# A change to a kernel

A Trainium2 kernel in raw Bass. Each change is traced through the code before it is run; then its result is given, and at the end why.

## The inputs

From the reference program:

~~~python
D_MODEL = 1024
BATCH = 1
SEQ = 128
DEPTH = 2
DEC_BATCH = 1
DEC_SEQ = 256
PAST_LEN = 128
GRID_W = 64
N_MIXERS = 2
N_A_LAYERS = (DEPTH + 1) // 2
N_B_LAYERS = DEPTH // 2
A_HEAD_DIM = 64
A_HEADS = D_MODEL // A_HEAD_DIM
A_KV_HEADS = 4
B_HEAD_DIM = 64
B_HEADS = D_MODEL // (2 * B_HEAD_DIM)
N_EXPERTS = 16
N_GROUPS = 4
EXPERTS_PER_GROUP = N_EXPERTS // N_GROUPS
TOP_K = 2
D_EXPERT = 512
N_MOD = 6
ROPE_THETA = 10000.0
Q_BLOCK = 128
EPS = 1e-6
kernel_name = 'hybrid_diffusion_gqa_diffattn_grouped_moe_step'
_drawn_inputs = setup_inputs
def setup_inputs(seed: int = 0) -> dict:
    key = jax.random.key(seed)
    ks = jax.random.split(key, 32)
    f32 = jnp.float32
    nrm = lambda k, shape, s: jax.random.normal(k, shape, f32) * s
    D = D_MODEL
    return {
        'x_prompt': nrm(ks[0], (BATCH, SEQ, D), 1.0),
        'x_sample': nrm(ks[1], (DEC_BATCH, DEC_SEQ, D), 1.0),
        'cache_k_a': nrm(ks[2], (DEC_BATCH, N_A_LAYERS, PAST_LEN, A_KV_HEADS, A_HEAD_DIM), 1.0),
        'cache_v_a': nrm(ks[3], (DEC_BATCH, N_A_LAYERS, PAST_LEN, A_KV_HEADS, A_HEAD_DIM), 1.0),
        'cache_k_b': nrm(ks[4], (DEC_BATCH, N_B_LAYERS, PAST_LEN, B_HEADS, 2, B_HEAD_DIM), 1.0),
        'cache_v_b': nrm(ks[5], (DEC_BATCH, N_B_LAYERS, PAST_LEN, B_HEADS, 2 * B_HEAD_DIM), 1.0),
        'c': nrm(ks[6], (DEC_BATCH, D), 1.0),
        'c_ctx': nrm(ks[7], (D,), 1.0),
        'w_mod': nrm(ks[8], (DEPTH, D, N_MOD * D), 0.5 * D ** -0.5),
        'b_mod': nrm(ks[9], (DEPTH, N_MOD * D), 0.02),
        'g_attn': 1.0 + nrm(ks[10], (DEPTH, D), 0.02),
        'g_ffn': 1.0 + nrm(ks[11], (DEPTH, D), 0.02),
        'w_qkv_a': nrm(ks[12], (N_A_LAYERS, D, (A_HEADS + 2 * A_KV_HEADS) * A_HEAD_DIM), D ** -0.5),
        'w_o_a': nrm(ks[13], (N_A_LAYERS, A_HEADS * A_HEAD_DIM, D), (A_HEADS * A_HEAD_DIM) ** -0.5),
        'g_q_a': 1.0 + nrm(ks[14], (N_A_LAYERS, A_HEAD_DIM), 0.02),
        'g_k_a': 1.0 + nrm(ks[15], (N_A_LAYERS, A_HEAD_DIM), 0.02),
        'w_qkv_b': nrm(ks[16], (N_B_LAYERS, D, 3 * D), D ** -0.5),
        'w_o_b': nrm(ks[17], (N_B_LAYERS, D, D), D ** -0.5),
        'lam_q1': nrm(ks[18], (N_B_LAYERS, B_HEAD_DIM), 0.1),
        'lam_k1': nrm(ks[19], (N_B_LAYERS, B_HEAD_DIM), 0.1),
        'lam_q2': nrm(ks[20], (N_B_LAYERS, B_HEAD_DIM), 0.1),
        'lam_k2': nrm(ks[21], (N_B_LAYERS, B_HEAD_DIM), 0.1),
        'g_sub_b': 1.0 + nrm(ks[22], (N_B_LAYERS, 2 * B_HEAD_DIM), 0.02),
        'w_router': nrm(ks[23], (D, N_EXPERTS), D ** -0.5),
        'b_router': nrm(ks[24], (N_EXPERTS,), 0.01),
        'w_gate': nrm(ks[25], (DEPTH, N_EXPERTS, D, D_EXPERT), D ** -0.5),
        'w_up': nrm(ks[26], (DEPTH, N_EXPERTS, D, D_EXPERT), D ** -0.5),
        'w_down': nrm(ks[27], (DEPTH, N_EXPERTS, D_EXPERT, D), D_EXPERT ** -0.5),
        'g_final': 1.0 + nrm(ks[28], (D,), 0.02),
    }
def setup_inputs(seed=0):
    import zlib
    import numpy as np
    out = dict(_drawn_inputs(seed))
    spreads = {}
    factors = {'g_attn': 2.943,
     'g_q_a': 8.0,
     'g_k_a': 3.014,
     'lam_q2': 2.893,
     'lam_k2': 2.685,
     'g_sub_b': 25.651,
     'g_final': 7.495,
     'cache_k_a': 8.0,
     'cache_v_a': 8.0,
     'cache_k_b': 8.0,
     'cache_v_b': 8.0}
    for name, (base, spread) in spreads.items():
        noise = np.random.default_rng([zlib.crc32(name.encode()), seed]).standard_normal(out[name].shape)
        drawn = base * np.exp(spread * noise) if base else spread * noise
        out[name] = __import__('jax').numpy.asarray(drawn.astype(out[name].dtype))
    for name, factor in factors.items():
        out[name] = (out[name] * factor).astype(out[name].dtype)
    return out
~~~

## The kernel

This version passes the check below. Parts that the changes do not touch are left out, as marked.

~~~python
from contextlib import ExitStack
import numpy as np
import concourse.bass as bass
from concourse import mybir
F32 = mybir.dt.float32
I32 = mybir.dt.int32
ALU = mybir.AluOpType
ACT = mybir.ActivationFunctionType
X = mybir.AxisListType.X
P = 128
D = 1024
NT = 3
KC = D // P
# ... lines 14 to 16 left out
CAP = 64
# ... lines 18 to 26 left out
C_ID, C_UP, C_ONE = 0, 128, 256
C_COS, C_SIN = 384, 512
C_REVE, C_REVG, C_THR, C_IOTA = 640, 656, 660, 665
C_TOK = C_IOTA + CAP
# ... lines 31 to 45 left out
def chunks(w):
    d, n = w.shape[-2:]
    w = w.reshape(w.shape[:-2] + (P, d // P, n // 512, 512))
    return np.ascontiguousarray(np.moveaxis(w, -2, -4)).reshape(w.shape[:-4] + (n // 512, P, d // P * 512))
def chunks_kp(w):
    d, n = w.shape[-2:]
    w = w.reshape(w.shape[:-2] + (d // P, P, n // 512, 512))
    return np.ascontiguousarray(np.moveaxis(np.moveaxis(w, -4, -3), -2, -4)).reshape(w.shape[:-4] + (n // 512, P, d // P * 512))
def params(i):
    c = shape_constants()
    def cols(v):
        return np.moveaxis(v.reshape(v.shape[:-1] + (8, P)), -1, 0).reshape(P, -1)
    c[:, C_G:C_B] = cols(i["g_attn"])
    c[:, C_B:C_QK] = cols(i["b_mod"].reshape(2, N_MOD, D)[:, 0:2])
    c[:, C_QK:C_SUB] = np.concatenate([i["g_q_a"][0], i["g_k_a"][0]])
    c[:, C_SUB:C_LAM] = i["g_sub_b"][0]
    c[:, C_WR:C_BR] = np.moveaxis(i["w_router"].reshape(8, P, E), 0, 1).reshape(P, 8 * E)
    c[:, C_BR:C_G2] = i["b_router"]
    c[:, C_G2:C_B2] = cols(i["g_ffn"])
    c[:, C_B2:C_BEFORE] = cols(i["b_mod"].reshape(2, N_MOD, D)[:, 3:5])
    return c
def shape_constants():
    c = np.zeros((P, C_N), np.float32)
    c[:, C_ID:C_ID + P] = np.eye(P)
    c[:, C_UP:C_UP + P] = np.triu(np.ones((P, P)))
    c[:, C_ONE:C_ONE + P] = 1.0
    inv = np.power(np.float32(10000.0), -np.arange(0, 32, 2, dtype=np.float32) / np.float32(32))
    for t in range(2):
        tok = np.arange(P) + P * t
        row = (tok // GRID_W).astype(np.float32)[:, None] * inv
        col = (tok % GRID_W).astype(np.float32)[:, None] * inv
        c[:, C_COS + 64 * t:C_COS + 64 * (t + 1)] = np.concatenate([np.cos(row)] * 2 + [np.cos(col)] * 2, 1)
        c[:, C_SIN + 64 * t:C_SIN + 64 * (t + 1)] = np.concatenate(
            [-np.sin(row), np.sin(row), -np.sin(col), np.sin(col)], 1)
    c[:, C_REVE:C_REVE + E] = E - np.arange(E)
    c[:, C_REVG:C_REVG + NG] = NG - np.arange(NG)
    c[:, C_THR:C_THR + 5] = CAP * np.arange(1, 6)
    c[:, C_IOTA:C_IOTA + CAP] = np.arange(1, CAP + 1)
    c[:, C_BEFORE:C_BEFORE + 16] = np.tril(np.ones((4, 4)), -1).reshape(-1)
    c[:, [C_WIDE + e for e in WIDE]] = 1.0
    c[:, C_KEY:C_KEY + E] = np.where(np.arange(E) < DEEP, 1e5 - 1e4 * np.arange(E), E - 1 - np.arange(E))
    c[:, C_RANK:C_RANK + E] = RANK_AT
    c[:, C_TOK:C_TOK + NT] = np.arange(P)[:, None] + P * np.arange(NT) - NO_ROW
    return c
def hybrid_step_kernel(nc, t_):
    with ExitStack() as ctx:
# ... lines 92 to 94 left out
        def S(name):
            if name not in sems:
                sems[name] = ctx.enter_context(nc.semaphore(name))
            return sems[name]
# ... lines 99 to 105 stand in the diff
                     more_stored=1, hot_scaled=1, w_turned=1, wT_ready=1, joined=3, ld_y0=32, ld_y1=32,
                     ld_y2=32, y_scaled=3, h_stored=48, idx_main=E // 2 - 1, idx_ready=E // 2 - 1,
                     x_rows=16 * (E // 2 - 1))
# ... lines 109 to 113 left out
        def at(name, l, n):
            if name.endswith("_more"):
                return tile_sem(name, l), n
            return S(name), n + (FIRST[name] if l == 1 else 0)
        mod_d = nc.dram_tensor("mod_scratch", [2, 2, N_MOD * D], F32, kind="Internal").ap()
        h_d = nc.dram_tensor("h_scratch", [NT * P, D], F32, kind="Internal").ap()
        y_d = nc.dram_tensor("y_scratch", [TILES * CAP, D], F32, kind="Internal").ap()
        ring = sb("ring", [P, NSLOT, SLOT])
        x = sb("x", [P, NT, D])
        gate_bc = sb("gate_bc", [P, 2, D])
        gate_ffn = sb("gate_ffn", [P, 2, D])
# ... lines 125 to 136 left out
        rsm = sb("rsm", [P, 4, 2])
# ... lines 138 to 145 left out
        PS = ctx.enter_context(nc.psum_tensor("PS", [P, 8, 512], F32))
# ... lines 147 to 159 left out
        ident = cf[:, C_ID:C_ID + P]
# ... lines 161 to 171 left out
        oT = r3.rearrange("p (k n) -> p k n", k=KC)
        v = work[:, W_V:W_V + 4096].rearrange("p (t n) -> p t n", t=4)
        kc = gate_bc[:, 0, :]
        kT = work[:, W_KT:W_KT + 4096].rearrange("p (k n) -> p k n", k=KC)
# ... lines 176 to 182 stand in the diff
        tmp1 = work[:, W_P:W_P + 1024]
        tmp2 = work[:, W_P + 1024:W_P + 2048]
        hperm = r1.rearrange("p (t n) -> p t n", t=NT)
# ... lines 186 to 190 left out
        xTp = gate_flat[:, 0:1024].rearrange("p (k n) -> p k n", k=KC)
        sg = gate_flat[:, 1024:1536].rearrange("p (b n) -> p b n", b=2)
        hE = gate_flat[:, 1536:2048].rearrange("p (b n) -> p b n", b=2)
# ... lines 194 to 201 left out
        wT = [xTx.rearrange("p k n -> p (k n)")[:, 0:NT * P], modsb[:].rearrange("p a b -> p (a b)")[:, D:D + NT * P]]
        JOIN = (2, 4, 6)
        gate_join = work[:, W_S + 3136:W_S + 4160].rearrange("p (v n) -> p v n", v=2)
        ygate = [[ys[:, 0, :], ys[:, 1, :]], [ys[:, 2, :], modsb[:].rearrange("p a b -> p (a b)")[:, 0:512]]]
        gfin = ring[:, 3, 0:D]
        xrow = modsb[:].rearrange("p a b -> p (a b)")[:, 0:D]
        xro = modsb[:].rearrange("p a b -> p (a b)")[:, D:D + 512]
# ... lines 209 to 260 left out
        def _(sp):
            freed = [None] * NSLOT
            def load(kind, l, j):
# ... lines 264 to 267 left out
                src = {"mod": t_["w_mod"][l], "qkv": wqkv[l], "wo": wo[l]}[kind]
                if (kind, l, j) == ("qkv", 0, 0):
                    sp.dma_start(ring[:, s, 0:2048], src[j][:, 0:2048]).then_inc(w_ready[s], 16)
                    return
                sp.dma_start(ring[:, s, :], src[j]).then_inc(w_ready[s], 16)
            def part(l, i, m, half, before, e=None):
                w = (t_["w_gate"], t_["w_up"], t_["w_down"])[m]
                src = w[l, i:i + 1] if e is None else w[l, bass.ds(e, 1)]
# ... lines 276 to 278 left out
                sp.dma_start(to, src.rearrange("a p n -> (a p) n")[:, 2048 * half:2048 * (half + 1)]).then_inc(sem, 16)
# ... lines 280 to 327 left out
        def _(pool):
# ... lines 329 to 331 left out
            pool.memset(zero, 0.0).then_inc(S("cs_zero"), 1)
# ... lines 333 to 340 left out
            def row_bc(dst, l, vec, m, sem):
                pool.dma_start(dst, bc(mod_d[l, vec, m * D:(m + 1) * D])).then_inc(S(sem), 16)
# ... lines 343 to 348 left out
            def states(l):
                n = 256 if l == 0 else 1024
                pool.wait_ge(*at("qkv_copied", l, 9 if l == 0 else 18))
                pool.dma_start(t_[f"state_v{l}"], v[:, 0, 0:n]).then_inc(S("state_out"), 16)
                if l == 0:
                    pool.wait_ge(*at("qk_ready", 0, 1))
                pool.dma_start(t_[f"state_k{l}"], k_[:, 0, 0:n]).then_inc(S("state_out"), 16)
            def ffn_rows(l):
                pool.wait_ge(*at("o_done", l, 24))
                for vec in range(2):
                    row_bc(gate_bc[:, vec, :], l, vec, 2, "ld_gate_attn")
                pool.dma_start(gbc, bc(t_["g_ffn"][l])).then_inc(S("ld_rows"), 16)
                for vec in range(2):
                    row_bc(sbc[:, vec, 0, :], l, vec, 3, "ld_rows")
                    row_bc(sbc[:, vec, 1, :], l, vec, 4, "ld_rows")
# ... lines 364 to 376 left out
            def moe_dmas(l):
                pool.wait_ge(*at("h_stored", l, 48))
                for pair in range(1, E // 2):
                    gather_x(l, pair)
                    if pair == 1:
                        for vec in range(2):
                            row_bc(gate_ffn[:, vec, :], l, vec, 5, "ld_gate_ffn")
# ... lines 384 to 392 left out
                                                bass.IndirectOffsetOnAxis(ap=rti[:, NT * k + t:NT * k + t + 1], axis=0),
                                                bounds_check=TILES * CAP - 1, oob_is_err=False).then_inc(S(f"ld_y{t}"), 16)
                if l == 1:
# ... lines 396 to 403 stand in the diff
            pool.wait_ge(*at("mod_stored", 0, 32))
            pool.wait_ge(S("y_cleared"), 16)
            ffn_rows(0)
# ... lines 407 to 410 left out
            states(1)
# ... lines 412 to 416 left out
            for t in range(NT):
                pool.wait_ge(S("y_ready"), t + 1)
                dst = t_["y_prompt"] if t == 0 else t_["y_sample"][P * (t - 1):P * t, :]
                pool.dma_start(dst, yk[0][:, t, :]).then_inc(S("y_out"), 16)
            pool.wait_ge(S("y_out"), 16 * NT)
        steps = [(t, pr) for t in range(NT) for pr in range(8)]
# ... lines 423 to 427 left out
        def pT_bank(l, i, m):
            return 4 + m if l == 0 else 4 + i % 2
        def blocks_of(t):
            return [0] if t == 0 else [1, 2, 3]
        def kcols(t):
            return slice(0, P) if t == 0 else slice(P, 4 * P)
        QK_BANK = (1, 3, 5, 6)
# ... lines 435 to 445 left out
        def _(pe):
# ... lines 447 to 450 left out
            def mod_slot(l, j):
# ... lines 452 to 456 left out
                for k in range(KC):
                    for g in range(4):
                        mm = pe.matmul(PS[32 * g:32 * g + 32, 7, 0:P], cs[:, k, :],
                                       ring[:, s, 512 * k + P * g:512 * k + P * (g + 1)], start=(k == 0), stop=(k == KC - 1))
                mm.then_inc(S("mod_ps"), 1)
# ... lines 462 to 475 left out
            def first_projection():
                s = slot_ready("qkv", 0, 0)
                for half in range(2):
                    if half:
                        pe.wait_ge(w_second[s], 16)
                    for t in range(NT):
                        pe.wait_ge(*at("hT_act" if half else "hT_dve", 0, t + 1))
                        for k in range(4 * half, 4 * half + 4):
                            if t == 2 and k == 2:
                                turn_cols(0, 6, (1, 3))
                            mm = pe.matmul(PS[:, 2 * t, :], hT[:, k, P * t:P * (t + 1)], ring[:, s, 512 * k:512 * (k + 1)],
                                           start=(k == 0), stop=(k == KC - 1))
                        if half:
                            mm.then_inc(S("qkv_done"), 1)
# ... lines 490 to 495 left out
            def add_rows(l, t):
                pe.wait_ge(*at("r_ready", l, t + 1))
                for g in range(2):
                    mm = pe.matmul(PS[:, JOIN[t] + g, :], ident, yk[0][:, t, 512 * g:512 * (g + 1)], start=False, stop=t > 0)
                if t:
                    mm.then_inc(S("joined"), 1)
            def project(l, kind, nslots, lhs, ready, within=None, first=0):
                for j in range(first, nslots):
                    s = slot_ready(kind, l, j)
                    for t in range(NT):
# ... lines 506 to 510 left out
                        for k in range(KC):
                            if within:
                                within(j, t, k)
                            mm = pe.matmul(PS[:, 2 * t, :], lhs[:, k, P * t:P * (t + 1)], ring[:, s, 512 * k:512 * (k + 1)],
                                           start=(k == 0), stop=(k == KC - 1))
                        mm.then_inc(S(f"{kind}_done"), 1)
# ... lines 517 to 530 left out
            def qk_transposes(l):
# ... lines 532 to 534 left out
                for n, (what, b, a, cnt) in enumerate(qk_groups(l)):
# ... lines 536 to 543 left out
                    for c in range(cnt):
                        i = a + c
                        if what == "k":
                            src = kc[:, P * i:P * (i + 1)] if b == 3 else k_[:, b, P * i:P * (i + 1)]
                        else:
                            src = q[:, b, P * i:P * (i + 1)]
                        tr = pe.transpose(PS[:, QK_BANK[n % 4], P * c:P * (c + 1)], src, ident)
                    tr.then_inc(S("qk_turned"), 1)
            def scores(l, i):
                t, pr = steps[i]
                nk = P * len(blocks_of(t))
# ... lines 555 to 561 left out
                for m in range(2):
                    mm = pe.matmul(PS[:, 2 * (i % 2) + m, 0:nk], qT[64 * m:64 * m + 64, pr, P * t:P * (t + 1)],
                                   kT[64 * m:64 * m + 64, pr // 4 if l == 0 else pr, kcols(t)], start=True, stop=True)
                mm.then_inc(S("s_done"), 1)
            def turn_p(l, i):
                t, pr = steps[i]
                pe.wait_ge(*(at("p_ready", 0, i + 1) if l == 0 else (S("a_ready"), i + 1)))
                if l == 0 and i:
                    pe.wait_ge(*at("pT_act", l, i))
# ... lines 571 to 576 stand in the diff
                tr.then_inc(S("p_turned"), 1)
# ... lines 578 to 596 stand in the diff
                for i in range(n + 3):
                    if i < n:
                        scores(l, i)
# ... lines 600 to 602 left out
                        mod_slot(*MOD_WITHIN[l][i])
                    if i >= 3:
                        times_v(l, i - 3)
# ... lines 606 to 617 stand in the diff
                    pe.wait_ge(*at("oT_act", l, t + 1))
                return f
            def turn_ffn(l):
                pe.wait_ge(*at("mod_sb", l, 12))
                for i in range(4):
                    tr = pe.transpose(PS[:, 7, P * i:P * (i + 1)], modsb[:, 6 + i, :], ident)
# ... lines 624 to 628 left out
            def x_turn(l, t, sides):
                B = (1, 3) if t % 2 == 0 else (5, 7)
                for half in sides:
                    pe.wait_ge(*at("x_attn", l, NT * half + t + 1))
# ... lines 633 to 636 left out
                    for c in range(4):
                        tr = pe.transpose(PS[:, B[half], P * c:P * (c + 1)],
                                          x[:, t, P * (4 * half + c):P * (4 * half + c + 1)], ident)
                    tr.then_inc(S("hr_turned"), 1)
            def logits(l, t, sides=(0, 1)):
                if t == 0:
                    pe.wait_ge(S("cols_ready"), 3 * l + 3)
                for half in sides:
                    pe.wait_ge(*at("hr_dve" if half else "hr_act", l, t + 1))
                    for k in range(4 * half, 4 * half + 4):
                        mm = pe.matmul(PS[:, 6, E * t:E * (t + 1)], hTr[:, t % 2, half, P * (k % 4):P * (k % 4 + 1)],
                                       w2[:, min(t, 1), k, :], start=(k == 0), stop=(k == KC - 1))
                    if half:
                        mm.then_inc(S("logits"), 1)
# ... lines 651 to 661 left out
            def stay_busy(n):
                for i in range(n):
                    pe.matmul(PS[:, 5, :], ident, x[:, 0, 512 * (i % 2):512 * (i % 2 + 1)], start=True, stop=True)
            def ranks(l):
# ... lines 666 to 669 left out
                for t in range(NT):
                    mm = pe.matmul(PS[:, 4, 0:16], ones, R(16 * t, 16), start=(t == 0), stop=(t == NT - 1))
                mm.then_inc(S("ranks"), 1)
            def experts(l):
# ... lines 674 to 677 left out
                def pick_first():
                    pe.wait_ge(*at("one_hot_main", l, 1))
                    pe.wait_ge(*at("h_ready", l, NT))
                    for k in range(KC):
                        for t in range(NT):
                            mm = pe.matmul(PS[:, 0 if k < 4 else 6, P * (k % 4):P * (k % 4 + 1)], hperm[:, t, P * k:P * (k + 1)],
                                           hotp[:, t, :], start=(t == 0), stop=(t == NT - 1))
                        if k % 4 == 3:
                            mm.then_inc(S("pick_one"), 1)
                def index_pair(pair):
# ... lines 688 to 691 left out
                    for t in range(NT):
                        mm = pe.matmul(PS[:, 6, 0:1], hot[:, t, :], cf[:, C_TOK + t:C_TOK + t + 1],
                                       start=(t == 0), stop=(t == NT - 1))
                    mm.then_inc(S("idx_main"), 1)
# ... lines 696 to 701 left out
                def pick_further(e, nth):
                    pe.wait_ge(*at("one_hot_more", l, nth + e))
                    for t in range(NT):
                        for g in range(2):
                            mm = pe.matmul(PS[CAP * g:CAP * (g + 1), 4, :], hotx[:, t, :], hperm[:, t, 512 * g:512 * (g + 1)],
                                           start=(t == 0), stop=(t == NT - 1))
                    mm.then_inc(tile_sem("x_picked_more", l), 1)
# ... lines 709 to 719 left out
                def gate_up(b, e, nth, between=None):
# ... lines 721 to 725 left out
                    for k in range(KC):
# ... lines 727 to 733 left out
                        for g in range(2):
                            mm = pe.matmul(PS[64 * g:64 * g + 64, 4 * b + 1, :],
# ... lines 736 to 738 left out
                        if k == 3 and not b:
                            mm.then_inc(S("gu_half"), 1)
                    mm.then_inc(tile_sem(f"gu_{tag(b)}", l), 1)
                def turn_w():
                    pe.wait_ge(*at("hot_scaled", l, 1))
                    for i in range(2):
                        for t in range(NT):
                            for g in range(2):
                                mm = pe.matmul(PS[CAP * g:CAP * (g + 1), 4 + i, P * t:P * (t + 1)],
                                               hotp[:, t, CAP * i:CAP * (i + 1)], ident, start=True, stop=True)
                    mm.then_inc(S("w_turned"), 1)
                def join(i):
                    pe.wait_ge(*at("wT_ready", l, 1))
                    for t in range(NT):
                        vec = min(t, 1)
                        pe.wait_ge(*at("y_gated", l, 3 + vec if i else 2))
                        for g in range(2):
                            mm = pe.matmul(PS[:, JOIN[t] + g, :], wT[i][CAP * g:CAP * (g + 1), P * t:P * (t + 1)],
                                           ygate[vec][i][CAP * g:CAP * (g + 1), :], start=(i == 0 and t == 0),
                                           stop=(i == 1 and t == 0))
                        if i == 1 and t == 0:
                            mm.then_inc(S("joined"), 1)
# ... lines 761 to 765 left out
                def down(b, e, nth, bank=3):
# ... lines 767 to 773 left out
                    for f in range(4):
                        if f == 2:
                            weights(2, 1, e)
                        for g in range(2):
                            mm = pe.matmul(PS[64 * g:64 * g + 64, 4 * b + bank, :],
                                           hTt[:, b, f % 2, 64 * (f // 2):64 * (f // 2) + 64],
                                           w[:, 1024 * f + 512 * g:1024 * f + 512 * (g + 1)], start=(f == 0), stop=(f == 3))
                        if f == 1 and not b:
                            mm.then_inc(S("down_half"), 1)
                    mm.then_inc(tile_sem(f"down_{tag(b)}", l), 1)
# ... lines 784 to 865 left out
        def _(dve):
# ... lines 867 to 883 left out
            def norm_attn(l, t):
                dve.wait_ge(*at("sq_attn", l, t + 1))
                rstd(1, 1.0 / D, t)
                src = summed(t) if l else x[:, t, :]
                dve.tensor_scalar(xn[:, t, :], src, rs[:, t:t + 1], None, ALU.mult).then_inc(S("xn_ready"), 1)
# ... lines 889 to 938 left out
            def norm_rope_a(w, src, nh, name):
# ... lines 940 to 942 left out
                for t in range(NT):
                    end = lambda ins, t=t: done(ins, name, t + 1)
                    a = src[:, t, 0:nh * 64]
                    link(dve.tensor_tensor(by_head(a, nh), by_head(a, nh),
                                           rs[:, nh * t:nh * (t + 1)].unsqueeze(2).to_broadcast([P, nh, 64]), ALU.mult))
                    if t == 0:
                        end(dve.tensor_tensor(by_head(a, nh), by_head(a, nh),
                                              gqk[:, w, :].unsqueeze(1).to_broadcast([P, nh, 64]), ALU.mult))
                    else:
                        rope(a, nh, rope_qk[:, w, 0, t - 1, :], rope_qk[:, w, 1, t - 1, :], end)
            def qk_norm_rope(l):
# ... lines 954 to 957 left out
                for w, src in enumerate((q, k_)):
                    dve.wait_ge(*at("qkv_copied", 1, 6 * (w + 1)))
                    for t in (1, 2):
                        cos, sin = (cf[:, o + 64 * (t - 1):o + 64 * t] for o in (C_COS, C_SIN))
                        rope(src[:, t, :], 16, cos, sin,
                             (lambda ins, t=t: done(ins, "qk_ready", NT + t)) if w else link)
            def evac_group(l, n, what, b, a, cnt, copy):
                src = PS[:, QK_BANK[n % 4], 0:P * cnt].rearrange("p (c n) -> p c n", c=cnt)
                dst = (kT if what == "k" else qT)[:, a:a + cnt, P * b:P * (b + 1)]
                return copy(dst, src)
            def qk_even(l):
                for n, (what, b, a, cnt) in enumerate(qk_groups(l)):
# ... lines 970 to 972 left out
            def row_max(l, i):
                t, pr = steps[i]
                nk = P * len(blocks_of(t))
                dve.wait_ge(*at("s_done", l, i + 1))
                dve.tensor_reduce(nm[:, i % 2, :], PS[:, 2 * (i % 2):2 * (i % 2) + 2, 0:nk], X, ALU.max,
                                  negate=True).then_inc(S("nm_ready"), 1)
            def after_exp(l, i):
                t, pr = steps[i]
                nk = P * len(blocks_of(t))
                r = rsm[:, i % 4, :]
                dve.wait_ge(*at("p_ready", l, i + 1))
                if l == 0:
                    if i >= 4:
                        dve.wait_ge(S("o_copied"), i - 3)
                    dve.reciprocal(r, sm[:, i % 4, :]).then_inc(S("rsm_ready"), 1)
# ... lines 988 to 990 left out
                link(dve.tensor_scalar(pr_[:, i % 2, 0, 0:nk], pr_[:, i % 2, 0, 0:nk], r[:, 0:1], None, ALU.mult))
                dve.scalar_tensor_tensor(pr_[:, i % 2, 0, 0:nk], pr_[:, i % 2, 1, 0:nk], r[:, 1:2],
                                         pr_[:, i % 2, 0, 0:nk], ALU.mult, ALU.add).then_inc(S("a_ready"), 1)
            def take_pT(i):
                t, pr = steps[i]
                nk = P * len(blocks_of(t))
# ... lines 997 to 1011 stand in the diff
            def sub_var(o, n):
                dve.wait_ge(S("o_squared"), o + n)
                roots[0] += 1
# ... lines 1015 to 1018 left out
            def sub_scale(lo, hi):
                for n in range(lo, hi):
# ... lines 1021 to 1023 left out
                    if h == 7:
                        done(ins, "o_ready", t + 1)
# ... lines 1026 to 1042 left out
            def oT_even(l, ts):
                dve.wait_ge(*at("state_out", l, 32))
                for g in (2 * t for t in ts):
                    dve.wait_ge(*at("o_turned", l, g + 1))
                    dve.tensor_copy(oT[:, 0:4, P * (g // 2):P * (g // 2 + 1)],
                                    PS[:, g, :].rearrange("p (c n) -> p c n", c=4)).then_inc(S("oT_dve"), 1)
            def attn_to_ffn(l):
# ... lines 1050 to 1052 left out
                for j in range(2):
# ... lines 1054 to 1059 left out
                    for t in range(NT):
                        n = NT * j + t
                        dve.wait_ge(*at("wo_done", l, n + 1))
# ... lines 1063 to 1242 left out
            def experts(l):
# ... lines 1244 to 1260 left out
                def scale_hot():
                    h4 = hotp.rearrange("p t (i n) -> p t i n", i=2)
                    dve.tensor_tensor(h4, h4, wq.unsqueeze(3).to_broadcast([P, NT, 2, CAP]), ALU.mult).then_inc(S("hot_scaled"), 1)
# ... lines 1264 to 1276 left out
                def first_further(e):
                    link(dve.tensor_scalar(rkx[:], rkq[:, NT * e:NT * (e + 1)], -float(CAP), None, ALU.add))
                    one_hot(hotx.unsqueeze(1), rkx[:].unsqueeze(1)).then_inc(tile_sem("one_hot_more", l), 1)
# ... lines 1280 to 1290 left out
                def next_further(e):
# ... lines 1292 to 1295 left out
                    one_hot(hotx.unsqueeze(1), rkx[:].unsqueeze(1)).then_inc(tile_sem("one_hot_more", l), 1)
# ... lines 1297 to 1340 left out
                for e in range(2, E):
# ... lines 1342 to 1344 left out
                    if e == 4:
# ... lines 1346 to 1348 left out
                        for vec in range(2):
                            for g in range(2):
                                side = slice(CAP * g, CAP * (g + 1))
                                ins = dve.tensor_copy(gate_join[side, vec, :], gate_ffn[side, vec, 512 * g:512 * (g + 1)])
# ... lines 1353 to 1363 left out
            def weighted(l, t):
# ... lines 1365 to 1367 left out
                last = dve.tensor_tensor(yk[0][:, t, :], yk[0][:, t, :], gate_ffn[:, min(t, 1), :], ALU.mult)
# ... lines 1369 to 1372 left out
            def last_norm(t):
                dve.wait_ge(S("sq_attn"), 2 * NT + 1 + t)
                rstd(1, 1.0 / D, t)
# ... lines 1376 to 1390 left out
            lam0 = 0.8 - 0.6 * float(np.exp(-0.3))
# ... lines 1392 to 1396 left out
            link(dve.tensor_tensor(small[:, 4:5], small[:, 3:4], small[:, 2:3], ALU.subtract))
            link(dve.tensor_scalar(small[:, 4:5], small[:, 4:5], -lam0, None, ALU.add))
            rope_tables()
# ... lines 1400 to 1406 stand in the diff
            weighted(0, 0)
            keep_gated(0, 1)
            weighted(0, 1)
# ... lines 1410 to 1419 left out
            oT_even(1, (0, 1))
# ... lines 1421 to 1423 left out
            oT_even(1, (2,))
# ... lines 1425 to 1434 left out
        def _(act):
            def square(tag, dst, t, src=None):
                act.activation(dst, x[:, t, :] if src is None else src, ACT.Square,
# ... lines 1438 to 1449 left out
            def take_mod(l, j):
# ... lines 1451 to 1453 left out
                act.copy(modsb[:, j, :], PS[:, 7, 0:P]).then_inc(S("mod_sb"), 1)
# ... lines 1455 to 1464 left out
            def take_qkv(l, js):
                for j in js:
                    for t in range(NT):
                        act.wait_ge(*at("qkv_done", l, NT * j + t + 1))
                        src = PS[:, 2 * t, :]
                        if j < 2 and l == 0:
                            ins = act.copy(q[:, t, 512 * j:512 * (j + 1)].rearrange("p (r f d) -> p f r d", r=4, f=2),
                                           src.rearrange("p (f r d) -> p f r d", f=2, r=4))
                        elif j < 2:
                            ins = act.mul(q[:, t, 512 * j:512 * (j + 1)], src, 0.125)
                        elif l == 0:
                            act.copy(k_[:, t, 0:256], src[:, 0:256])
                            ins = act.copy(v[:, t, 0:256], src[:, 256:512])
                        elif j < 4:
                            ins = act.copy(k_[:, t, 512 * (j - 2):512 * (j - 1)], src)
                        else:
                            ins = act.copy(v[:, t, 512 * (j - 4):512 * (j - 3)], src)
                        ins.then_inc(S("qkv_copied"), 1)
            def square_heads(name, src, nh, o, copied):
                act.wait_ge(S("qkv_copied"), copied)
                for t in range(NT):
                    n = nh * 64
                    act.activation(sqb[:, o + n * t:o + n * (t + 1)], src[:, t, 0:n], ACT.Square).then_inc(S(name), 1)
            def qk_odd(l):
                for n, (what, b, a, cnt) in enumerate(qk_groups(l)):
                    if n % 2 == 1:
                        act.wait_ge(*at("qk_turned", l, n + 1))
                        src = PS[:, QK_BANK[n % 4], 0:P * cnt].rearrange("p (c n) -> p c n", c=cnt)
                        act.copy((kT if what == "k" else qT)[:, a:a + cnt, P * b:P * (b + 1)], src).then_inc(S("qkT_act"), 1)
            def exps(l, i):
                t, pr = steps[i]
                nk = P * len(blocks_of(t))
# ... lines 1497 to 1499 left out
                if i >= 4 and l == 0:
                    act.wait_ge(S("rsm_ready"), i - 3)
                for m in range(2):
                    ins = act.activation(pr_[:, i % 2, m, 0:nk], PS[:, 2 * (i % 2) + m, 0:nk], ACT.Exp,
                                         bias=nm[:, i % 2, m:m + 1], accum_out=sm[:, i % 4, m:m + 1])
                ins.then_inc(S("p_ready"), 1)
# ... lines 1506 to 1516 stand in the diff
                if i >= 2:
                    act.wait_ge(S("o_squared"), i - 1)
                act.activation(sqo[:, i % 2, :], q[:, t, P * pr:P * (pr + 1)], ACT.Square,
                               accum_out=ss[:, 8 * t + pr:8 * t + pr + 1]).then_inc(S("o_squared"), 1)
# ... lines 1521 to 1541 left out
            def oT_odd(l, ts):
                act.wait_ge(*at("state_out", l, 32))
                for g in (2 * t + 1 for t in ts):
                    act.wait_ge(*at("o_turned", l, g + 1))
                    act.copy(oT[:, 4:8, P * (g // 2):P * (g // 2 + 1)],
                             PS[:, g, :].rearrange("p (c n) -> p c n", c=4)).then_inc(S("oT_act"), 1)
            def turned_x(l, t):
# ... lines 1549 to 1551 left out
                act.copy(hTr[:, t % 2, 0, :], PS[:, 1 if t % 2 == 0 else 5, :]).then_inc(S("hr_act"), 1)
            def route(l):
                for t in range(NT):
                    if t == 2:
                        turned_x(l, t)
                    act.wait_ge(*at("x_attn", l, NT + t + 1))
# ... lines 1558 to 1563 left out
            def experts(l):
# ... lines 1565 to 1574 left out
                act.copy(ss[0:1, 20:21], cf[0:1, 0:1]).then_inc(S("y_main"), 1)
                act.copy(ss[0:1, 21:22], cf[0:1, 0:1]).then_inc(tile_sem("y_more", l), 1)
                act.copy(ss[0:1, 22:23], cf[0:1, 0:1]).then_inc(tile_sem("y_stored_more", l), HALVES)
# ... lines 1578 to 1624 left out
                act.copy(ss[0:1, 23:24], cf[0:1, 0:1]).then_inc(S("more_stored"), 1)
# ... lines 1626 to 1640 left out
            for l in range(2):
# ... lines 1642 to 1648 left out
                    for slot in MOD_BEFORE:
                        take_mod(*slot)
                else:
# ... lines 1652 to 1661 stand in the diff
                    for t in range(NT):
                        act.wait_ge(*at("joined", 0, t + 1))
                        square("attn", k_[:, t, :], t, summed(t))
# ... lines 1665 to 1667 left out
                        act.copy(x[:, t, :], summed(t)).then_inc(S("x_kept"), 1)
# ... lines 1669 to 1673 left out
_INS = ['x_prompt', 'x_sample', 'cache_k_a', 'cache_v_a', 'cache_k_b', 'cache_v_b', 'c', 'c_ctx', 'w_mod', 'b_mod',
        'g_attn', 'g_ffn', 'w_qkv_a', 'w_o_a', 'g_q_a', 'g_k_a', 'w_qkv_b', 'w_o_b', 'lam_q1', 'lam_k1', 'lam_q2',
# ... lines 1676 to 1678 left out
def kernel(**inputs):
    import concourse.bacc as _bacc
    from concourse.bass_utils import run_bass_kernel_spmd as _run
# ... lines 1682 to 1689 stand in the diff
    laid["cond"] = np.ascontiguousarray(np.concatenate([given["c_ctx"].reshape(P, KC), given["c"][0].reshape(P, KC)], 1))
    laid["params"] = params(given)
    laid["lam"] = np.tile(np.concatenate([given[f"lam_{n}"][0] for n in ("q1", "k1", "q2", "k2")]), (P, 1))
    gone = ("c", "c_ctx", "g_attn", "g_q_a", "g_k_a", "g_sub_b", "lam_q1", "lam_k1", "lam_q2", "lam_k2", "w_router", "b_router")
    for name, a in [(n, laid.get(n, given[n])) for n in _INS if n not in gone] + [(n, laid[n]) for n in ("cond", "params", "lam")]:
# ... lines 1695 to 1701 left out
    return (y_p.reshape(1, 128, 1024), y_s.reshape(1, 256, 1024), k_a.reshape(1, 1, 128, 4, 64),
            v_a.reshape(1, 1, 128, 4, 64), k_b.reshape(1, 1, 128, 8, 2, 64), v_b.reshape(1, 1, 128, 8, 128))
~~~

## The check

Each version is built for the chip and then run in the instruction-level simulator with its race detector on. The run must end, and the outputs must be finite and agree with the reference within bounds. A version can fail by a data race, a semaphore race, a deadlock, NaN or inf, wrong values, a read of memory that it has not written, or a refusal by the build. The simulator fills memory that was never written with NaN and refuses most reads of bytes that still belong to an earlier tile.

## Change 1, to the kernel above

~~~diff
--- before.py
+++ after.py
@@ -99,7 +99,7 @@
         FIRST = dict(mod_ps=12, cols_turned=4, mod_sb=12, mod_stored=32, ld_gate_attn=32, ld_cache=32, xn_ready=3,
                      xn_turned=6, mod_bias=32, hT_dve=3, hT_act=3, qkv_done=9, qkv_copied=9, qk_ready=3, qk_turned=10, qkT_dve=5,
                      qkT_act=5, state_out=32, s_done=24, nm_ready=24, p_ready=24, p_turned=24, pT_act=24, pT_dve=24,
-                     o_done=24, o_copied=24, o_ready=3, o_turned=6, oT_dve=3, oT_act=3, wo_done=6, wo_copied=6, x_attn=6,
+                     o_done=24, o_copied=24, o_ready=3, o_turned=0, oT_dve=0, oT_act=0, wo_done=6, wo_copied=6, x_attn=6,
                      sq_attn=3, sq_ffn=3, ld_rows=80, ld_gate_ffn=32, h_ready=3, hr_turned=6, hr_dve=3,
                      hr_act=3, logits=3, lg_ready=1, sig_ready=1, oh_ready=1, ranks=2, nx_ready=1, order_ready=1, ranks_ready=1, rows_ready=1,
                      y_main=E - 1, y_gated=4, x_kept=3, r_ready=3, y_stored0=16 * (E - 2), y_stored1=16 * (E - 2),
@@ -176,7 +176,9 @@
         pr_ = work[:, W_P:W_P + 1536].rearrange("p (i m n) -> p i m n", i=2, m=2)
         gate_flat = gate_bc[:].rearrange("p a b -> p (a b)")
         ptt = gate_flat[:, 0:1536].rearrange("p (i m n) -> p i m n", i=2, m=2)
-        zero = gate_flat[:, 1536:2048]
+        pt0 = gate_flat[:, 0:768].rearrange("p (i n) -> p i n", i=2)
+        ptr = gate_flat[:, 768:1792].rearrange("p (i n) -> p i n", i=2)
+        zero = gate_ffn[:, 0, 0:512]
         lamv = gate_bc[:, 1, 0:256].rearrange("p (a b) -> p a b", a=4)
         sqo = work[:, W_SQ:W_SQ + 2 * P].rearrange("p (a b) -> p a b", a=2)
         sqb = work[:, W_KT:W_KT + 4096]
@@ -396,8 +398,8 @@
                     pool.dma_start(gfin, bc(t_["g_final"])).then_inc(S("ld_gfin"), 16)
             pool.wait_ge(S("lam_dots"), 1)
             cache(0)
+            states(0)
             mod_store(0)
-            states(0)
             pool.wait_ge(S("cs_zero"), 2)
             pool.dma_start(y_d[(E - 2) * CAP:].rearrange("r n -> (r n)").rearrange("(p c n) -> p c n", p=P, n=512),
                            zero.unsqueeze(1).to_broadcast([P, XT + 2, 512])).then_inc(S("y_cleared"), 16)
@@ -571,6 +573,12 @@
                     pe.wait_ge(*at("pT_dve", l, i))
                 elif l:
                     pe.wait_ge(*at("pT_act", l, max(i - 1, 0)))
+                if l == 0:
+                    nk = P * len(blocks_of(t))
+                    pe.wait_ge(S("rsm_ready"), i + 1)
+                    for m in range(2):
+                        pe.matmul(PS[64 * m:64 * m + 64, 5, nk:nk + P], rsm[:, i % 4, m:m + 1].to_broadcast([P, 64]), ident,
+                                  start=True, stop=True)
                 for m in range(2 if l == 0 else 1):
                     for c in range(len(blocks_of(t))):
                         tr = pe.transpose(PS[:, pT_bank(l, i, m), P * c:P * (c + 1)], pr_[:, i % 2, m, P * c:P * (c + 1)], ident)
@@ -578,19 +586,21 @@
             def times_v(l, i):
                 t, pr = steps[i]
                 bl = blocks_of(t)
-                pe.wait_ge(*at("pT_act", l, i + 1))
-                if l == 0:
-                    pe.wait_ge(*at("pT_dve", l, i + 1))
                 if i or l:
                     pe.wait_ge(*at("o_copied", l, i))
-                for m in range(2 if l == 0 else 1):
+                if l == 0:
+                    pe.wait_ge(*at("pT_act", l, i + 1))
+                    pe.wait_ge(*at("pT_dve", l, i + 1))
                     for c, b in enumerate(bl):
-                        if l == 0:
+                        for m in range(2):
                             g = 2 * (pr // 4) + m
-                            out, vals = PS[:, 6, 64 * m:64 * m + 64], v[:, b, 64 * g:64 * g + 64]
-                        else:
-                            out, vals = PS[:, 6, 0:P], v[:, b, P * pr:P * (pr + 1)]
-                        mm = pe.matmul(out, ptt[:, i % 2, m, P * c:P * (c + 1)], vals, start=(c == 0), stop=(c == len(bl) - 1))
+                            mm = pe.matmul(PS[64 * m:64 * m + 64, 6, 0:P], v[:, b, 64 * g:64 * g + 64],
+                                           (ptr if m else pt0)[:, i % 2, P * c:P * (c + 1)], start=(c == 0), stop=(c == len(bl) - 1))
+                else:
+                    pe.wait_ge(*at("pT_act", l, i + 1))
+                    for c, b in enumerate(bl):
+                        mm = pe.matmul(PS[:, 6, 0:P], ptt[:, i % 2, 0, P * c:P * (c + 1)], v[:, b, P * pr:P * (pr + 1)],
+                                       start=(c == 0), stop=(c == len(bl) - 1))
                 mm.then_inc(S("o_done"), 1)
             def attention(l):
                 n = len(steps)
@@ -606,12 +616,15 @@
             def o_transposes(l, t):
                 for g in (2 * t, 2 * t + 1):
                     half = g % 2
-                    pe.wait_ge(*(at("o_copied", 0, 8 * (t + 1)) if l == 0 else (S("o_ready"), t + 1)))
+                    pe.wait_ge(S("o_ready"), t + 1)
                     for c in range(4):
                         tr = pe.transpose(PS[:, g, P * c:P * (c + 1)], q[:, t, 4 * half + c::KC], ident)
                     tr.then_inc(S("o_turned"), 1)
             def oT_ready(l):
                 def f(t):
+                    if l == 0:
+                        pe.wait_ge(*at("o_copied", 0, 8 * (t + 1)))
+                        return
                     for u in ((0, 1), (), (2,))[t]:
                         o_transposes(l, u)
                     pe.wait_ge(*at("oT_dve", l, t + 1))
@@ -997,15 +1010,15 @@
                 dve.wait_ge(*at("p_turned", 0, i + 1))
                 if i >= 2:
                     dve.wait_ge(*at("o_done", 0, i - 1))
-                dve.tensor_copy(ptt[:, i % 2, 0, 0:nk], PS[:, 4, 0:nk]).then_inc(S("pT_dve"), 1)
+                dve.tensor_copy(pt0[:, i % 2, 0:nk], PS[:, 4, 0:nk]).then_inc(S("pT_dve"), 1)
             def take_o(l, i):
                 t, pr = steps[i]
                 dve.wait_ge(*at("o_done", l, i + 1))
                 if l == 0:
-                    dst = q[:, t, :].rearrange("p (m f d) -> p m f d", m=2, f=2)[:, pr // 4, :, 64 * (pr % 4):64 * (pr % 4) + 64]
-                    src = PS[:, 6, 0:P].rearrange("p (f d) -> p f d", f=2)
-                    dve.wait_ge(S("rsm_ready"), i + 1)
-                    dve.tensor_tensor(dst, src, rsm[:, i % 4, :].unsqueeze(2).to_broadcast([P, 2, 64]),
+                    nk = P * len(blocks_of(t))
+                    if i == 0:
+                        dve.wait_ge(*at("state_out", 0, 32))
+                    dve.tensor_tensor(oT[:, pr, P * t:P * (t + 1)], PS[:, 6, 0:P], ptr[:, i % 2, nk:nk + P],
                                       ALU.mult).then_inc(S("o_copied"), 1)
                 else:
                     dve.tensor_copy(q[:, t, P * pr:P * (pr + 1)], PS[:, 6, 0:P]).then_inc(S("o_copied"), 1)
@@ -1400,7 +1413,6 @@
             qk_norm_rope(0)
             qk_even(0)
             attention(0)
-            oT_even(0, range(NT))
             attn_to_ffn(0)
             route(0)
             experts(0)
@@ -1506,11 +1518,13 @@
             def take_pT(l, i):
                 t, pr = steps[i]
                 nk = P * len(blocks_of(t))
-                m = 1 if l == 0 else 0
                 act.wait_ge(*at("p_turned", l, i + 1))
                 if i >= 2:
-                    act.wait_ge(*at("o_done", l, i - 1))
-                act.copy(ptt[:, i % 2, m, 0:nk], PS[:, pT_bank(l, i, m), 0:nk]).then_inc(S("pT_act"), 1)
+                    act.wait_ge(*(at("o_copied", 0, i - 1) if l == 0 else at("o_done", 1, i - 1)))
+                if l == 0:
+                    act.copy(ptr[:, i % 2, 0:nk + P], PS[:, 5, 0:nk + P]).then_inc(S("pT_act"), 1)
+                else:
+                    act.copy(ptt[:, i % 2, 0, 0:nk], PS[:, pT_bank(1, i, 0), 0:nk]).then_inc(S("pT_act"), 1)
             def square_o(i):
                 t, pr = steps[i]
                 act.wait_ge(*at("o_copied", 1, i + 1))
@@ -1652,10 +1666,10 @@
                     take_qkv(1, range(6))
                 qk_odd(l)
                 attention(l)
-                oT_odd(l, (0, 1))
                 if l == 1:
+                    oT_odd(l, (0, 1))
                     root(8, 16)
-                oT_odd(l, (2,))
+                    oT_odd(l, (2,))
                 route(l)
                 experts(l)
                 if l == 0:
@@ -1682,8 +1696,9 @@
     nc = _bacc.Bacc("TRN2", target_bir_lowering=False, num_devices=1, dynamic_dma_scratch_size=8192)
     arrays, tensors = {}, {}
     given = {n: np.ascontiguousarray(inputs[n]) for n in _INS}
-    laid = {n: chunks(given[n]) for n in ("w_mod", "w_o_a", "w_o_b")}
+    laid = {n: chunks(given[n]) for n in ("w_mod", "w_o_b")}
     laid |= {n: chunks_kp(given[n]) for n in ("w_qkv_a", "w_qkv_b")}
+    laid["w_o_a"] = chunks_kp(np.moveaxis(given["w_o_a"].reshape(1, 2, 2, 4, 64, D), 3, 2).reshape(1, D, D))
     for n in ("w_gate", "w_up", "w_down"):
         w = given[n]
         laid[n] = np.ascontiguousarray(np.moveaxis(w.reshape(w.shape[:2] + (-1, P, w.shape[-1])), 2, 3)).reshape(w.shape[:2] + (P, SLOT))
~~~

### Trace

1. The diff, hunk by hunk.
- `FIRST`: `o_turned`, `oT_dve`, `oT_act` go to 0.
- Views: `pt0` = gate_flat 0:768 ([2,384]), `ptr` = 768:1792 ([2,512]); `zero` moves from gate_flat 1536:2048 to `gate_ffn[:, 0, 0:512]`.
- Pool: `states(0)` moves ahead of `mod_store(0)`.
- PE `turn_p`: for l=0, a wait on `rsm_ready` and two matmuls into bank 5, columns nk:nk+128.
- PE `times_v`: l=0 produces the transposed output, in bank 6 partitions 64m:64m+64, moving operand `pt0`/`ptr`.
- `o_transposes`/`oT_ready`: l=0 waits only on `o_copied`.
- DVE `take_pT` writes `pt0`; `take_o` writes `oT` directly, with `ptr[:, i%2, nk:nk+P]` as second operand.
- `oT_even(0)` and `oT_odd(0)` removed.
- ACT `take_pT` copies nk+128 columns of bank 5 to `ptr`.
- Host: `w_o_a` rows permuted and laid by `chunks_kp`.

2. Semaphore bases. Do any layer-0 increments of the three zeroed names remain? `o_turned` comes from `o_transposes`, which `oT_ready(0)` no longer reaches because of its `return`; `oT_dve` and `oT_act` came from `oT_even(0, range(NT))` and the two `oT_odd` calls, now absent for l=0. So layer 1 starts at 0, and `at("oT_dve", 1, t + 1)` means 1, 2, 3. The counts agree. Any waits on these names in omitted lines cannot be judged.

3. The new matmuls in `turn_p`. `rsm[:, i % 4, m:m+1].to_broadcast([P, 64])` is the stationary operand, [128,64]; with `ident` moving, the output is [64,128], each row holding 1/sum per query. Columns: t=0 has nk=128, so 128:256; t≥1 has nk=384, so 384:512, exactly the end of the 2 KiB bank. Following transposes into columns 0:nk of bank 5 may clear bits but leave data, as the Trainium skill's PSUM page states that only bits are cleared, so the reciprocals survive.

4. Is bank 5 still being read by ACT when these are issued? The kept lines for `l == 0 and i` wait `pT_act` ≥ i and `pT_dve` ≥ i ahead of the insertion; at i=1 ACT's copy of trip 0 is complete, at i=23 that of trip 22. Closed.

5. `rsm` reuse: trip 4 rewrites slot 0 after `dve.wait_ge(S("o_copied"), i - 3)`, that is o_copied ≥ 1. That follows `o_done` 1, which follows PE's in-order matmuls of trip 0, including the `rsm` read. Trip 23 waits 20 and overwrites slot 3, last used by trip 19. For deadlock, PE turn 0 needs `rsm_ready` 1, given by DVE's `after_exp(0, 0)` after `p_ready` 1. The relative order of `after_exp` and `take_pT` in DVE's loop is omitted; the printed waits have no cycle of their own.

6. `times_v(0, i)`. `v[:, b, 64g:64g+64]` [128,64] against `pt0`/`ptr` [128,128] gives [64,128] at partitions 0 and 64 of bank 6. The two accumulation groups interleave over c, but lie in quadrants 0-1 and 2-3; `first_mm` clears only the quadrants written. Bank reuse waits `o_copied` ≥ i. Sound.

7. Arithmetic of `oT` and `w_o_a`. q was stored as (r f d) per 512, so pr=4j+r and m=f, head 8j+4f+r. The result row is 64f+d in chunk pr. The host reshape (1, j, f, r, 64, D) with axis 3 moved to 2 gives row 128·pr+64f+d, and `chunks_kp` takes row 128k+p. These match.

8. `oT` during attention. It is `r3`; DVE waits `state_out` 32 at i=0 before its first write, and `states(0)` now stands ahead of `mod_store(0)`. Its waits, `qkv_copied` 9 and `qk_ready` 1, precede attention in the producers' order, so DVE is not stuck behind modulation slots done within attention. Region contents other than those are in omitted lines.

9. `zero` in `gate_ffn`: the memset increments `cs_zero`, the `y_cleared` DMA follows a wait for 2, and the later load by `row_bc(gate_ffn[:, vec, :], ...)` comes after `pool.wait_ge(S("y_cleared"), 16)`. No printed line puts another access between.

10. Reuse of `ptr` inside the loop. DVE's `take_o(i)` now reads `ptr` after PE is finished with it. ACT's `take_pT` at i≥2 therefore waits `o_copied` ≥ i-1: trip 2 waits for take_o(0), trip 23 for take_o(21). That hazard is met within attention.

11. What about the next writer after attention? `ptr` lies in `gate_bc`: slot 1 is gate_flat 1280:1792, and its reciprocal columns for t=2 are 1280+384 to 1280+512, i.e. 1664:1792, within `gate_bc[:, 1, :]` (1024:2048). The last trip, i=23 (t=2, pr=7), uses slot 1. Pool then runs `ffn_rows(0)`: `pool.wait_ge(*at("o_done", l, 24))`, then `row_bc(gate_bc[:, vec, :], l, vec, 2, "ld_gate_attn")`, whose DMA for vec=1 writes all of 1024:2048.

12. Does anything order that DMA after take_o(23)? DVE itself waits `dve.wait_ge(*at("o_done", l, i + 1))`, also 24, and then reads `ptr[:, 1, 384:512]`. Both sides are released by the same PE increment. Pool's earlier waits are `mod_stored` 32 and `y_cleared` 16; the first covers DMAs from the modulation scratch, the second the zero fill, and neither counts a DVE `take_o`. The `ffn_rows` body up to the first `row_bc` is printed whole, and `row_bc` has no wait. `o_copied` 24 is the value that would mark the read finished, and Pool never waits on it.

13. Was this safe earlier? The former `take_o` read bank 6 and `rsm` only; `ptt` in `gate_bc` was last read by PE's times_v, which `o_done` 24 does cover. The change made DVE a reader of these bytes beyond `o_done`. take_o(22) reads slot 0, gate_flat 1152:1280, also inside vec=1; it is not the problem, since PE's times_v(23) waited `o_copied` 23 before `o_done` 24. Only trip 23 is exposed. DMA latency may keep the values right on the clock, but no semaphore orders the pair.

14. Weighing. The unordered DVE read of `gate_flat[1664:1792]` against the Pool DMA write follows from printed lines and is there on every schedule, so the race detector should report it at the end of layer-0 attention. A deadlock from the omitted DVE loop order or a leftover wait is only possible. The arithmetic and bank reuse hold. The forecast is a data race on `gate_bc`.

Verdict before the run: it fails with a data race (chance of passing: 6 in 100).

### Result

The version failed with a data race.

~~~text
RaceCondition: Single-core race (core 0)
WRITE(gate_bc) without proper synchronization with prior op READ(gate_bc) which is DVE instruction #189, but this WRITE is only synchronized with DVE instructions through #188. The current op is SDMA packets on SWDGE queue 0 (qPoolDynamic) engines 0,1,2,3,4,5,6,7,8,9,10,11,12,13,14,15 (#10 on engine 0).
Prior Instruction I-8231 : DVE TensorTensor wait:S[o_done]>=24 out=[dt.float32@work_set+9088:[[19520, 128], [1, 128]]] in=[dt.float32@PS_set+3072:[[4096, 128], [1, 128]], dt.float32@gate_bc_set+1664:[[2048, 128], [1, 128]]] op=AluOpType.mult  update:S[o_copied]++1
Current Instruction I-1480 :  PL DMACopy out=[dt.float32@gate_bc_set+1024:[[2048, 128], [1, 1024]]] in=[dt.float32@mod_scratch_set+8192:[[0, 128], [1, 1024]]] queue=qPoolDynamic mode=Copy oob_is_err=True cce_op=AluOpType.bypass single_packet=False ant_dge_precooked=False  update:S[ld_gate_attn]+=16
~~~

## Trying a fix

Steps 11 to 13 found it: the write at `gate_bc_set+1024` is the `row_bc` DMA for vec=1 on `qPoolDynamic`. The unordered read at 1664 is `take_o(0, 23)`, DVE #189, which increments `o_copied`. `ffn_rows` must wait for `o_copied` 24, since `o_done` 24 precedes that read.

~~~diff
--- before.py
+++ after.py
@@ -357,5 +357,5 @@
                 pool.dma_start(t_[f"state_k{l}"], k_[:, 0, 0:n]).then_inc(S("state_out"), 16)
             def ffn_rows(l):
-                pool.wait_ge(*at("o_done", l, 24))
+                pool.wait_ge(*at("o_copied", l, 24))
                 for vec in range(2):
                     row_bc(gate_bc[:, vec, :], l, vec, 2, "ld_gate_attn")
~~~

`o_copied` 24 comes with the completion of DVE #189, and each `take_o` itself waits for `o_done`, so PE's reads stay covered. In layer 1 the wait becomes 48, matching another 24 increments by DVE, and no attention step waits for these DMAs, so no cycle appears. The remaining risk is a second fault hidden behind this one, likely in an ordering that the removed layer-0 `oT` copies supplied or in the overlap of regions on left-out lines. Chance of passing: 80 in 100.

The patched version passed the check.

The run confirms that `o_copied` 24 orders the layer-0 DMA after DVE's last read; the patched version was not run on a chip. The patch cures the fault and keeps the whole change. In layer 1 it adds more order than needed: that `take_o` reads bank 6 alone, so `o_done` 48 would suffice, and the chance for these loads to overlap the last copy is given up. That "no attention step waits for these DMAs" partly rests on left-out lines.

## Why change 1 failed

The deciding rule, a conflicting write needs an order after the read, comes from the message; the waits come from the code. Before the change `take_o` read bank 6 and `rsm`, and PE was the last reader of `ptt`, so the PE increment protected the bytes of `ptt`.

The Trainium skill's architecture page calls unsynchronised concurrent access to the same memory a real hazard, so a result on a chip could be wrong; SWDGE's first-byte latency of about 1 µs would likely let the short read win (not run).

The trace in hindsight. The forecast was right, and steps 11 to 13 decided it.

Step 12's "Pool's earlier waits are `mod_stored` 32 and `y_cleared` 16" is incomplete: printed lines also show `lam_dots` 1, `cs_zero` 2, `qkv_copied` 9 and `qk_ready` 1. None covers the read, so the finding stands. Its "DMAs from the modulation scratch" rests on the left-out body of `mod_store`, and "from" is probably the wrong way round, since the printed `row_bc` reads `mod_d` after that wait. "Pool never waits on it" also spans omitted lines; the message confirms the missing order.

Steps 2, 5, 8 and 9 left leftover waits, DVE loop order, `oT` aliasing and `zero` partly open; the patched version's pass settles them for the simulator.

To carry over. When a change makes another engine read a scratch region after the stage whose semaphore frees it, check that every later writer of those bytes, a prefetching DMA included, is ordered after the new reader's completion, by a wait on it or through a chain of other waits, especially for the last trip.
